# A change to a kernel

A Trainium2 kernel in raw Bass. Each change is traced through the code before it is run; then its result is given, and at the end why.

## The inputs

From the reference program:

~~~python
D_MODEL = 1024
BATCH = 1
SEQ = 1024
DEPTH = 2
EPS = 1e-6
Q_BLOCK = 128
HEAD_DIM = 64
MIX_WIDTH = D_MODEL
A_V = 2 * HEAD_DIM
A_WIDTH = MIX_WIDTH // 2
A_HEADS = A_WIDTH // A_V
B_WINDOWS = (2, 4, 8, 16)
B_GROUPS = len(B_WINDOWS)
B_WIDTH = MIX_WIDTH - A_WIDTH
B_GROUP_DIM = B_WIDTH // B_GROUPS
EVEN_IN = 2 * (2 * A_HEADS * HEAD_DIM) + A_WIDTH + B_WIDTH
C_WIDTH = MIX_WIDTH // 2
CONV_W = 3
D_WIDTH = MIX_WIDTH - C_WIDTH
D_HEADS = D_WIDTH // HEAD_DIM
D_BRANCHES = ((128, 1), (512, 4), (2048, 16))
ODD_IN = 3 * C_WIDTH + 3 * D_WIDTH
D_FF = -(-8 * D_MODEL // (3 * 256)) * 256
N_EVEN = (DEPTH + 1) // 2
N_ODD = DEPTH // 2
kernel_name = "hybrid_diffattn_pool_shortconv_dilated"
_drawn_inputs = setup_inputs
def setup_inputs(seed: int = 0) -> dict:
    key = jax.random.key(seed)
    ks = jax.random.split(key, 24)
    f32 = jnp.float32
    def nrm(k, shape, scale):
        return jax.random.normal(k, shape, f32) * scale
    return {
        "x": nrm(ks[0], (BATCH, SEQ, D_MODEL), 1.0),
        "norm_mix": 1.0 + nrm(ks[1], (DEPTH, D_MODEL), 0.05),
        "norm_ffn": 1.0 + nrm(ks[2], (DEPTH, D_MODEL), 0.05),
        "ev_w_in": nrm(ks[3], (N_EVEN, D_MODEL, EVEN_IN), D_MODEL ** -0.5),
        "ev_w_out": nrm(ks[4], (N_EVEN, MIX_WIDTH, D_MODEL), MIX_WIDTH ** -0.5),
        "ev_q_gain": 1.0 + nrm(ks[5], (N_EVEN, HEAD_DIM), 0.05),
        "ev_k_gain": 1.0 + nrm(ks[6], (N_EVEN, HEAD_DIM), 0.05),
        "ev_lambda_q1": nrm(ks[7], (N_EVEN, HEAD_DIM), 0.1),
        "ev_lambda_k1": nrm(ks[8], (N_EVEN, HEAD_DIM), 0.1),
        "ev_lambda_q2": nrm(ks[9], (N_EVEN, HEAD_DIM), 0.1),
        "ev_lambda_k2": nrm(ks[10], (N_EVEN, HEAD_DIM), 0.1),
        "ev_subln_gain": 1.0 + nrm(ks[11], (N_EVEN, A_V), 0.05),
        "ev_pool_w": nrm(ks[12], (N_EVEN, B_GROUPS, B_GROUP_DIM, B_GROUP_DIM), B_GROUP_DIM ** -0.5),
        "ev_pool_scale": 1.0 + nrm(ks[13], (N_EVEN, B_WIDTH), 0.1),
        "od_w_in": nrm(ks[14], (N_ODD, D_MODEL, ODD_IN), D_MODEL ** -0.5),
        "od_w_out": nrm(ks[15], (N_ODD, MIX_WIDTH, D_MODEL), MIX_WIDTH ** -0.5),
        "od_conv_w": nrm(ks[16], (N_ODD, CONV_W, C_WIDTH), CONV_W ** -0.5),
        "od_q_gain": 1.0 + nrm(ks[17], (N_ODD, HEAD_DIM), 0.05),
        "od_k_gain": 1.0 + nrm(ks[18], (N_ODD, HEAD_DIM), 0.05),
        "ffn_w_gate": nrm(ks[19], (DEPTH, D_MODEL, D_FF), D_MODEL ** -0.5),
        "ffn_w_up": nrm(ks[20], (DEPTH, D_MODEL, D_FF), D_MODEL ** -0.5),
        "ffn_w_down": nrm(ks[21], (DEPTH, D_FF, D_MODEL), D_FF ** -0.5),
    }
def setup_inputs(seed=0):
    import zlib
    import numpy as np
    out = dict(_drawn_inputs(seed))
    spreads = {}
    factors = {'ev_lambda_k1': 170.816,
     'ev_lambda_q2': 6.904,
     'ev_lambda_k2': 8.0,
     'od_q_gain': 8.0,
     'od_k_gain': 8.0,
     'ev_lambda_q1': 64.0}
    for name, (base, spread) in spreads.items():
        noise = np.random.default_rng([zlib.crc32(name.encode()), seed]).standard_normal(out[name].shape)
        drawn = base * np.exp(spread * noise) if base else spread * noise
        out[name] = __import__('jax').numpy.asarray(drawn.astype(out[name].dtype))
    for name, factor in factors.items():
        out[name] = (out[name] * factor).astype(out[name].dtype)
    return out
~~~

## The kernel

This version passes the check below. Parts that the changes do not touch are left out, as marked.

~~~python
from contextlib import ExitStack
import numpy as np
import concourse.bass as bass
from concourse import mybir
F32 = mybir.dt.float32
F32R = mybir.dt.float32r
BF16 = mybir.dt.bfloat16
ALU = mybir.AluOpType
ACT = mybir.ActivationFunctionType
AX_X = mybir.AxisListType.X
P = 128
TOK = 1024
D = 1024
NT = TOK // P
KC = D // P
HALF = 512
FF = 2816
FC = FF // P
FG = FC // 2
EPS = 1e-6
MASKED = -1.0e30
HD = 64
UNITS = 4
# ... lines 24 to 42 left out
class Tally:
    def __init__(self, eng, sem):
        self.eng, self.sem, self.n, self.reg = eng, sem, 0, 0
# ... lines 46 to 48 left out
    def wait(self):
        self.eng.wait_ge(self.sem, self.reg + self.n if not isinstance(self.reg, int) else self.n)
# ... lines 51 to 53 left out
def trunk(nc, a, out):
    ctx = ExitStack()
    with ctx:
        base = (nc.sbuf_base + 31) // 32 * 32
        names = {}
        def at(name, shape, dt, offset):
            size = int(np.prod(shape[1:])) * (2 if dt == BF16 else 4)
            names[name] = (offset, size)
            return nc.alloc_sbuf_tensor_at(name, shape, dt, offset=base + offset)
        KB = 1024
        oX, oHH, oHL = 0, 32 * KB, 64 * KB
        oA, oB, oC, oV = 96 * KB, 112 * KB, 128 * KB, 160 * KB
        oRG, oRD, oT = 176 * KB, 184 * KB, 192 * KB
        oK = 200 * KB
        X = at("X", [P, NT, D], F32, oX)
        HH = at("HH", [P, KC, TOK], F32R, oHH)
# ... lines 70 to 80 stand in the diff
        WVh = at("WVh", [P, KC, HALF], F32R, oC)
        WVl = at("WVl", [P, KC, HALF], F32R, oC + 16 * KB)
        QK = at("QK", [P, 2 * UNITS, TOK], F32, oC)
        V = at("V", [P, NT, HALF], F32, oV)
        RG = at("RG", [P, 2, KC, P], F32, oRG)
        SQ = [at(f"SQ{b}", [P, HALF], F32, oRG + 2 * KB * b) for b in range(2)]
        QN = [at(f"QN{b}", [P, HALF], F32, oRG + 4 * KB + 2 * KB * b) for b in range(2)]
# ... lines 88 to 93 stand in the diff
        DIST = at("DIST", [P, TOK], F32, oT)
        MASK = at("MASK", [P, TOK], F32, oT + 4 * KB)
        GB = at("GB", [P, D], F32, oK)
        JUNK = at("JUNK", [P, D], BF16, oK + 4 * KB)
        PW = at("PW", [P, 4, P], F32, oK + 4 * KB)
        IDN = at("IDN", [P, P], F32, oK + 6 * KB)
        so = [oK + 6 * KB + 512]
# ... lines 101 to 104 left out
        K1 = [[at(f"K1{b}{m}", [P, TOK], F32R, oHH + 16 * KB * b + 4 * KB * m) for m in range(2)] for b in range(2)]
        K2 = [[at(f"K2{b}{m}", [P, TOK], F32R, oHH + 16 * KB * b + 8 * KB + 4 * KB * m) for m in range(2)] for b in range(2)]
        BIAS = [at(f"BIAS{m}", [P, TOK], F32, oHL + 4 * KB * m) for m in range(2)]
        PT = [at(f"PT{m}", [P, TOK], F32, oHL + 8 * KB + 4 * KB * m) for m in range(2)]
# ... lines 109 to 120 left out
        NMX = small("NMX", 4)
        DEN = small("DEN", 4)
# ... lines 123 to 126 left out
        LM = small("LM", 6)
        LV = at("LV", [P, 4, HD], F32, oB)
        LJ = at("LJ", [P, HD], F32, oB + 2 * KB)
        assert base + so[0] <= nc.sbuf_top, (base + so[0], nc.sbuf_top)
        PS = ctx.enter_context(nc.psum_tensor("PS", [P, 8 * HALF], F32))
        def bank(b, n=1):
            return PS[:, b * HALF:(b + n) * HALF]
        def sem(name):
# ... lines 135 to 140 stand in the diff
        gain_in = sems("gain_in", 4)
        consts_ok = sem("consts_ok")
        lam_sum, lam_exp = sem("lam_sum"), sem("lam_exp")
# ... lines 144 to 150 left out
        ht_done = sem("ht_done")
        wv_raw, wv_hi, wv_lo = sems("wv_raw"), sem("wv_hi"), sem("wv_lo")
        v_pe, v_out = sem("v_pe"), sem("v_out")
        ja_raw = [sems("ja_raw0"), sems("ja_raw1")]
        ja_hi, ja_lo, ja_pe = sems("ja_hi"), sems("ja_lo"), sems("ja_pe")
        ja_free = [sems("ja_free0", 2), sems("ja_free1", 3)]
# ... lines 157 to 171 left out
        o_pe = [sems("o_peA"), sems("o_peB")]
# ... lines 173 to 177 left out
        wo_raw, wo_hi, wo_lo = sems("wo_raw"), sem("wo_hi"), sem("wo_lo")
        od_pe, od_add = sems("od_pe"), sems("od_add")
        gu_raw, w_hi, w_lo, gu_pe = sems("gu_raw"), sems("w_hi"), sems("w_lo"), sems("gu_pe")
        silu_ok, mul_ok, hid_hi, hid_lo = sems("silu_ok"), sems("mul_ok"), sems("hid_hi"), sems("hid_lo")
        wd_raw, wd_hi, wd_lo = sems("wd_raw"), sems("wd_hi"), sems("wd_lo")
        fd_pe, fd_add = sems("fd_pe"), sems("fd_add")
# ... lines 184 to 190 left out
        V_COL = (1024, 2560)
        QK_COL = (0, 1536)
        JOBS = ([1536 + P * j for j in range(4)],
                [o + P * j for j in range(4) for o in (512, 1024, 0)])
        OUT_ORDER = ((2, 3, 0, 1), (0, 1, 2, 3))
        OUT_BANKS = 2 * NT
        STACKS = 6
        STACK = [(K1, 0, 0, TOK), (K1, 1, 0, TOK)] + [(QST, m, c0, c1) for c0, c1 in ((0, 256), (256, TOK)) for m in range(2)]
        def halves(m):
            rows = (slice(0, HD), slice(HD, P))
            return rows[m], rows[1 - m]
        def stack(step, b, u):
            into, m, c0, c1 = STACK[step]
            own, other = halves(m)
            dst = into[b][m] if into is K1 else into[m]
            row = UNITS + u if into is K1 else u
            return QK[own, row, c0:c1], dst[own, c0:c1], dst[other, c0:c1]
        TURNS = [(m, i, c) for i in range(NT) for m in range(2) for c in range(i // 4 + 1)]
        def turn_bank(L, m, i, c):
# ... lines 210 to 218 stand in the diff
                eng.wait_ge(fd_add[n // 2 - 1], 4 + (FG - 1) * OUT_BANKS + 2 * t + 2)
        block = ctx.enter_context(nc.Block())
        @block.sync
        def _(sp):
# ... lines 223 to 240 stand in the diff
                    elif L == 1:
                        sp.wait_ge(w_lo[0], FC)
                    sp.dma_start(RG[:, j % 2], wi[:, :, col:col + P]).then_inc(ja_raw[L][j % 2], 16)
                sp.wait_ge(wv_lo, 2 * L + 2)
                for s in range(2):
                    for q in range(4):
# ... lines 247 to 249 left out
                        col = QK_COL[L] + HALF * s
                        sp.dma_start(RQ[r % 2][:], wi[:, 2 * q:2 * q + 2, col:col + HALF]).then_inc(wq_raw[L][r % 2], 16)
                sp.wait_ge(uc_done, 4) if L == 0 else sp.wait_ge(ja_free[1][2], 1 + 4)
# ... lines 253 to 258 left out
                sp.dma_start(RD[:], wo[OUT_ORDER[L][0]]).then_inc(wo_raw[L], 16)
# ... lines 260 to 270 left out
                sp.wait_ge(s_pe[1][L], 8 * UNITS)
# ... lines 272 to 314 left out
        def _(pool):
            nc.gpsimd.memset(IDN[:], 0.0).then_inc(idn_ok, 1)
# ... lines 317 to 324 left out
            for L in range(2):
# ... lines 326 to 331 left out
                with pool.Fori(0, 2) as it:
                    for b in range(2):
                        for k in range(STACKS):
                            n = STACKS * (5 * L + 2 * it + b + 1) + k
                            src, hi, lo = stack(k, 1 - b, 2 if b else 2 * it + 1)
                            pool.wait_ge(stack_hi, n + 1)
                            pool.wait_ge(stack_lo, n)
                            nc.gpsimd.tensor_tensor(lo, src, hi.bitcast(F32), ALU.subtract).then_inc(stack_lo, 1)
# ... lines 340 to 343 left out
        @block.tensor
        def _(pe):
            def mm3(dst, lh, ll, rh, rl, first, last):
# ... lines 347 to 365 stand in the diff
                if t >= 4:
                    pe.wait_ge(v_out, NT * L + t - 3)
                for k in range(KC):
                    if t == 0 and k % 4 == 0:
                        pe.wait_ge(wv_lo, 2 * L + k // 4 + 1)
                    at_k = (k + 4) % KC
                    ts = slice(P * t, P * t + P)
                    last = mm3(bank(4 + t % 4), HH[:, k, ts], HL[:, k, ts], WVh[:, at_k, :], WVl[:, at_k, :], k == 0, k == KC - 1)
                last.then_inc(v_pe, 1)
            def down_tile(lh, ll, ck, wh, wl, t, n0, done, added):
                ts = slice(P * t, P * t + P)
                for n in range(2):
                    pe.wait_ge(added, n0 + 2 * t + n + 1)
                    cs = slice(HALF * n, HALF * n + HALF)
                    for r in range(2):
                        last = mm3(bank(4 + n + 2 * (t % 2)), lh[:, ck + r, ts], ll[:, ck + r, ts], wh[:, r, cs], wl[:, r, cs],
                                   r == 0, r == 1)
                    last.then_inc(done, 1)
            def score(L, m, b, g, i):
                pe.wait_ge(s_mx[m][L], g + i + 1)
                keys = P * (i + 1)
                for c0 in range(0, keys, HALF):
# ... lines 388 to 390 left out
                    last = pe.matmul(dst, q, K2[b][m][:, c0:c1], start=False, stop=True)
                last.then_inc(s_pe[m][L], 1)
            def turn(L, m, g, h, i):
# ... lines 394 to 397 left out
                for c in range(i // 4 + 1):
# ... lines 399 to 404 left out
                    for j in range(4 * c, min(4 * c + 4, i + 1)):
                        last = pe.transpose(turn_bank(L, m, i, c)[:, P * (j - 4 * c):P * (j - 4 * c) + P],
                                            PR[m][i % 2][:, P * j:P * j + P], IDN[:])
                last.then_inc(t_pe[m][L], 1)
            def weigh(L, m, u, g, h, i):
# ... lines 410 to 417 left out
                for j in range(i + 1):
                    last = pe.matmul(weighed(L, m, i), PT[m][:, P * j:P * j + P], V[:, j, bass.ds(off, w)],
                                     start=(j == 0), stop=(j == i))
                last.then_inc(o_pe[m][L], 1)
# ... lines 422 to 430 left out
            for L in range(2):
                if L == 0:
                    for t in range(NT + 2):
                        if t < NT:
                            norm_transpose(0, t)
                        if t >= 2:
                            value_tile(0, t - 2)
                else:
                    pe.wait_ge(hid_lo[0], FC)
                    pe.wait_ge(wd_lo[0], FG)
                    pe.wait_ge(mul_ok[0], FC)
# ... lines 442 to 453 stand in the diff
                per, pairs = (2, 2) if L == 0 else (6, 3)
                with pe.Fori(0, 2) as i:
                    for j in range(per):
                        pe.wait_ge(ja_lo[L], per * i + j + 1)
# ... lines 458 to 465 stand in the diff
                        for j in range(4):
                            last = pe.transpose(bank(t)[:, P * j:P * j + P], QN[t % 2][:, P * j:P * j + P], IDN[:])
                        last.then_inc(qk_tp, 1)
                    for q in range(4):
                        pe.wait_ge(wq_lo, 8 * L + 4 * s + q + 1)
# ... lines 471 to 476 stand in the diff
                                           q == 0 and r == 0, q == 3 and r == 1)
                            if q == 3:
                                last.then_inc(qk_pe, 1)
                                if t >= 4:
                                    qk_turn(t - 4)
                        if q < 3:
                            last.then_inc(wq_pe[L], 1)
# ... lines 484 to 529 left out
                def turn_y(j):
# ... lines 531 to 533 left out
                    else:
                        pe.wait_ge(o_ok[0][1], 2 + 8 * UNITS)
                        pe.wait_ge(o_ok[1][1], 2 + 8 * UNITS)
                    if j >= 2:
                        pe.wait_ge(yt_lo, 4 * L + j - 1)
                    for t in range(NT):
                        last = pe.transpose(PS[:, 1024 * (j % 2) + P * t:1024 * (j % 2) + P * t + P], Y[:, t, P * j:P * j + P], IDN[:])
                    last.then_inc(yt_pe, 1)
# ... lines 542 to 545 left out
                for m in range(L + 1):
                    pe.wait_ge(o_ok[m][L], 2 + 8 * UNITS)
                for g in range(4):
                    pair = OUT_ORDER[L][g]
                    pe.wait_ge(wo_lo, 4 * L + g + 1)
                    if g == 2:
                        pe.wait_ge(yt_lo, 4 * L + 4)
                    n = 2 * L + 1
# ... lines 554 to 570 stand in the diff
                    if s_mod % 2 == 0:
                        pe.wait_ge(hid_lo[L], 2 * grp + 2)
# ... lines 573 to 579 stand in the diff
                    for s in range(4):
                        gate_up(4 * i + s + 2, s % 2)
                        down_half(2 * i + s // 2, 4 * i + s, s)
                for s in range(16, 20):
                    gate_up(s + 2, s % 2)
# ... lines 585 to 589 left out
        def _(act):
            act.dma_start(SM[:], a["small"]).then_inc(const_in, 16)
            act.dma_start(COLS[:], a["columns"]).then_inc(const_in, 16)
            for j, nm in enumerate(("ev_lambda_q1", "ev_lambda_k1", "ev_lambda_q2", "ev_lambda_k2")):
                act.dma_start(LV[:, j, :], a[nm].broadcast_to([P, HD])).then_inc(lam_in, 16)
            def copy(dst, src, **kw):
                return nc.scalar.activation(dst, src, ACT.Copy, **kw)
            def norm_square(n, t):
                last_ready(act, n, t)
                if NT * n + t > 0:
                    act.wait_ge(sq_done, NT * n + t)
# ... lines 601 to 607 stand in the diff
                copy(V[:, t, :], bank(4 + t % 4)).then_inc(v_out, 1)
            def split_v(L, h):
                act.wait_ge(wv_raw[L], 16 * (h + 1))
# ... lines 611 to 617 stand in the diff
                    act.wait_ge(ja_pe[L], j - 1)
                elif L == 1:
                    act.wait_ge(gu_pe[0], FC)
                copy(WGh[0][:, j % 2], RG[:, j % 2]).then_inc(ja_hi[L], 1)
# ... lines 622 to 628 stand in the diff
                    act.wait_ge(wq_pe[L], 3 * ((r - 2) // 4) + (r - 2) % 4 + 1)
# ... lines 630 to 645 stand in the diff
                        split_job(L, (t - 4) // 2)
                    if L == 0 and t >= 6:
                        value_out(0, t - 6)
                    if L == 1 and t == NT:
                        split_v(1, 1)
                for t in range(NT - 3 if L == 0 else 0, NT):
# ... lines 652 to 657 stand in the diff
                            act.wait_ge(uc_done, j)
                        copy(T0[:], PS[:, 1024 * (j % 2):1024 * (j % 2) + 1024]).then_inc(ja_free[0][j % 2], 1)
                    elif j % 3 == 0:
                        if j > 0:
                            act.wait_ge(ja_free[1][1], 1 + j // 3)
# ... lines 663 to 669 stand in the diff
                    dst = QK[:, 4 * s:4 * s + 4, P * t:P * t + P]
                    c = 2 * L + s
                    copy(dst, bank(t).rearrange("p (j c) -> p j c", c=P), scale=GQ[:, c:c + 1]).then_inc(bank_free[L], 1)
                act.wait_ge(consts_ok, 3)
                for s in range(2):
                    for r in ((2, 3, 4), (6, 7))[s]:
                        split_qk(L, r)
                    for t in range(NT):
# ... lines 678 to 680 left out
                        nc.scalar.activation(SQ[t % 2][:], bank(t), ACT.Square).then_inc(qk_sq, 1)
# ... lines 682 to 687 left out
                def stack_high(k, b, u):
                    src, hi, _lo = stack(k, b, u)
                    copy(hi, src).then_inc(stack_hi, 1)
# ... lines 691 to 693 left out
                with act.Fori(0, 2) as it:
                    for b in range(2):
                        g = 16 * it + 8 * b
                        following = (1 - b, 2 if b else 2 * it + 1)
                        def expo(m, i):
# ... lines 699 to 701 left out
                            nc.scalar.activation(pr, pr, ACT.Exp, bias=NMX[:, c:c + 1], scale=-1.0,
                                                 accum_out=DEN[:, c:c + 1]).then_inc(s_ex[m][L], 1)
                        def turned(m, i):
                            act.wait_ge(t_pe[m][L], g + i + 3)
                            w = P * (i + 1) if L == 0 else min(HALF, P * (i + 1))
                            src = PS[:, 4 * HALF:4 * HALF + w] if L == 0 else turn_bank(1, m, i, 0)[:, 0:w]
# ... lines 708 to 746 left out
                def y_hi(j):
                    act.wait_ge(yt_pe, 4 * L + j + 1)
                    kw = dict(scale=SUBG[:, 0:1]) if L == 0 else {}
                    copy(HH[:, (0, 4)[L] + j, :], PS[:, 1024 * (j % 2):1024 * (j % 2) + 1024], **kw).then_inc(yt_hi, 1)
# ... lines 751 to 763 stand in the diff
                        nc.scalar.activation(YSQ[:, t, :], Y[:, t, :], ACT.Square).then_inc(y_sq, 1)
                    for c in range(4):
                        act.wait_ge(mx_pe, 2 * c + 2)
                        if c == 0:
                            act.wait_ge(c_ok, 8 * UNITS)
                            act.wait_ge(o_pe[0][0], 8 * UNITS)
                            act.wait_ge(const_in, 32)
                        copy(HH[:, 4 + c, :], PS[:, 1024 * (c % 2):1024 * (c % 2) + 1024], scale=PSC[:, c:c + 1]).then_inc(uh_hi[0], 1)
                    split_o(0)
                    act.wait_ge(y_ms, 1)
                    act.wait_ge(y_ok, NT)
# ... lines 775 to 797 stand in the diff
                def split_d(g):
                    act.wait_ge(wd_raw[L], 16 * g + 16)
                    if isinstance(g, int) and g == 0:
                        act.wait_ge(od_pe[L], 4 * OUT_BANKS)
                    else:
                        act.wait_ge(fd_pe[L], g * OUT_BANKS)
                    copy(WDh[:], RD[:]).then_inc(wd_hi[L], 1)
                def silu(c):
                    act.wait_ge(gu_pe[L], c + 1)
                    nc.scalar.activation(T0[:], bank(0, 2), ACT.Silu).then_inc(silu_ok[L], 1)
                def hidden_hi(c, slot):
                    act.wait_ge(mul_ok[L], c + 1)
                    copy(HIDh[:, slot, :], T1[:]).then_inc(hid_hi[L], 1)
# ... lines 811 to 836 left out
        def _(dve):
            seq = Tally(dve, dve_seq)
            v = nc.vector
            def low(dst, src, hi):
                return v.tensor_tensor(dst, src, hi.bitcast(F32), ALU.subtract)
            dve.wait_ge(const_in, 32)
# ... lines 843 to 853 stand in the diff
            def norm_apply(n, t):
                dve.wait_ge(rs_done, NT * n + t + 1)
                if t == 0:
# ... lines 857 to 859 left out
                last_ready(dve, n, t)
                v.scalar_tensor_tensor(out=(T0, T1)[t % 2][:], in0=X[:, t, :], scalar=RST[:, t:t + 1], in1=GB[:],
                                       op0=ALU.mult, op1=ALU.mult).then_inc(hn_done, 1)
# ... lines 863 to 874 stand in the diff
            def split_qk(L, r):
                dve.wait_ge(wq_hi, 8 * L + r + 1)
                low(WQl[r % 2][:], RQ[r % 2][:], WQh[r % 2][:]).then_inc(wq_lo, 1)
            def add(done, added, n, t, h):
                dve.wait_ge(done, n + 1)
                xs = X[:, t, HALF * h:HALF * h + HALF]
# ... lines 881 to 888 stand in the diff
                            dve.wait_ge(fd_add[0], 4 + (FG - 1) * OUT_BANKS)
                        for h in range(2):
                            add(fd_pe[0], fd_add[0], (FG - 1) * OUT_BANKS + 2 * t + h, t, h)
                    if 1 <= t <= NT:
                        norm_apply(n, t - 1)
                    if t >= 3:
# ... lines 895 to 900 stand in the diff
                        split_job(L, (t - 4) // 2)
                    if L == 1 and t == NT:
                        split_v(1, 1)
                if L == 0:
                    dve.wait_ge(lam_exp, 1)
                    seq.link(v.tensor_tensor(LM[:, 4:5], LM[:, 2:3], LM[:, 3:4], ALU.subtract))
                    seq.link(v.tensor_scalar(LM[:, 5:6], LM[:, 4:5], -1.0, -LAMBDA_INIT, ALU.mult, ALU.add))
                if L == 0:
# ... lines 909 to 914 stand in the diff
                            dst = T1[:] if src is not T1 and sh in (1, 4) else U[:, c, :]
                            seq.did(v.tensor_copy(dst[:, 0:sh], src[:, 0:sh]))
                            seq.link(v.tensor_tensor(dst[:, sh:TOK], src[:, sh:TOK], src[:, 0:TOK - sh], ALU.add))
                            src, sh = dst, 2 * sh
                        seq.link(v.tensor_tensor(src[:, 0:16], src[:, 0:16], SM[:, 16 + 16 * c:32 + 16 * c], ALU.mult))
                        v.scalar_tensor_tensor(out=U[:, c, :], in0=src, scalar=1.0 / w, in1=T0[:],
                                               op0=ALU.mult, op1=ALU.subtract).then_inc(uc_done, 1)
                else:
                    for c in range(4):
                        for j in range(3):
                            if 3 * c + j + 2 < 12:
                                split_job(1, 3 * c + j + 2)
                            if j == 1:
                                dve.wait_ge(ja_pe[1], 3 * c + 2)
                                dve.wait_ge(ja_free[1][0], 1 + c + 1)
                                v.tensor_tensor(T1[:], bank(2, 2), T0[:], ALU.mult).then_inc(ja_free[1][1], 1)
                                dve.wait_ge(ja_free[1][1], 1 + c + 1)
                                seq.link(v.tensor_scalar(U[:, c, :], T1[:], CW[:, 8 + c:9 + c], None, ALU.mult))
                                for back in (1, 2):
                                    w = CW[:, 8 - 4 * back + c:9 - 4 * back + c]
# ... lines 935 to 944 stand in the diff
                    seq.link(v.tensor_reduce(QSS[:, 8 * b:8 * b + 8], SQ[b][:].rearrange("p (g d) -> p g d", d=HD), AX_X, ALU.add))
                    v.tensor_scalar(QMS[:, 8 * b:8 * b + 8], QSS[:, 8 * b:8 * b + 8], 1.0 / HD, EPS, ALU.mult,
                                    ALU.add).then_inc(qk_ms, 1)
                def qk_apply(s, t):
# ... lines 949 to 952 left out
                    if L == 0:
                        dst = QN[b][:].rearrange("p (h m d) -> p m h d", m=2, d=HD)
                        src = bank(t).rearrange("p (m h d) -> p m h d", m=2, d=HD)
                        by = QRS[:, 8 * b:8 * b + 8].rearrange("p (m h o) -> p m h o", m=2, o=1).broadcast_to([P, 2, 4, HD])
                    else:
                        dst = QN[b][:].rearrange("p (g d) -> p g d", d=HD)
                        src = bank(t).rearrange("p (g d) -> p g d", d=HD)
                        by = QRS[:, 8 * b:8 * b + 8].rearrange("p (g o) -> p g o", o=1).broadcast_to([P, 8, HD])
                    v.tensor_tensor(dst, src, by, ALU.mult).then_inc(qk_n, 1)
# ... lines 962 to 973 left out
                for k in range(STACKS):
                    src, hi, lo = stack(k, 0, 0)
# ... lines 976 to 987 left out
                with dve.Fori(0, 2) as it:
                    att.reg = per_iter * it
                    for b in range(2):
                        u = 2 * it + b
                        g, h4 = 16 * it + 8 * b, 8 * it + 4 * b
                        def biased(m, i):
# ... lines 994 to 998 left out
                            v.tensor_tensor_reduce(out=PR[m][i % 2][:, 0:keys], in0=PS[:, 1024 * m:1024 * m + keys], in1=table,
                                                   scale=-1.0, scalar=3.0e38, op0=ALU.add, op1=ALU.min,
                                                   accum_out=NMX[:, c:c + 1]).then_inc(s_mx[m][L], 1)
# ... lines 1002 to 1006 left out
                        def combine(i):
# ... lines 1008 to 1014 left out
                            ks = slice(0, P * (i + 1))
# ... lines 1016 to 1058 left out
                def y_lo(j):
                    dve.wait_ge(yt_hi, 4 * L + j + 1)
                    src, c = PS[:, 1024 * (j % 2):1024 * (j % 2) + 1024], (0, 4)[L] + j
                    if L == 0:
                        v.scalar_tensor_tensor(out=HL[:, c, :], in0=src, scalar=SUBG[:, 0:1], in1=HH[:, c, :].bitcast(F32),
                                               op0=ALU.mult, op1=ALU.subtract).then_inc(yt_lo, 1)
                    else:
# ... lines 1066 to 1072 stand in the diff
                        dve.wait_ge(y_sq, t + 1)
                        seq.did(v.tensor_reduce(YSS[:, 4 * t:4 * t + 4], YSQ[:, t, :].rearrange("p (h d) -> p h d", d=P),
                                                AX_X, ALU.add))
                    seq.wait()
                    v.tensor_scalar(YSS[:], YSS[:], 1.0 / P, EPS, ALU.mult, ALU.add).then_inc(y_ms, 1)
                    for c in range(4):
                        dve.wait_ge(uh_hi[0], c + 1)
                        v.scalar_tensor_tensor(out=HL[:, 4 + c, :], in0=PS[:, 1024 * (c % 2):1024 * (c % 2) + 1024],
                                               scalar=PSC[:, c:c + 1], in1=HH[:, 4 + c, :].bitcast(F32),
                                               op0=ALU.mult, op1=ALU.subtract).then_inc(uh_lo[0], 1)
                    split_o(0)
                    dve.wait_ge(y_rs, 1)
                    for t in range(NT):
                        ys = Y[:, t, :].rearrange("p (h d) -> p h d", d=P)
                        by = YRS[:, 4 * t:4 * t + 4].rearrange("p (h o) -> p h o", o=1).broadcast_to([P, 4, P])
                        v.tensor_tensor(ys, ys, by, ALU.mult).then_inc(y_ok, 1)
                    for j in range(4):
                        for t in range(2 * j, 2 * j + 2):
# ... lines 1091 to 1113 stand in the diff
                def split_d(g):
                    dve.wait_ge(wd_hi[L], g + 1)
                    low(WDl[:], RD[:], WDh[:]).then_inc(wd_lo[L], 1)
                def product(c):
                    dve.wait_ge(silu_ok[L], c + 1)
                    if not isinstance(c, int) or c > 0:
                        dve.wait_ge(hid_lo[L], c)
                    v.tensor_tensor(T1[:], bank(2, 2), T0[:], ALU.mult).then_inc(mul_ok[L], 1)
                def hidden_lo(c, slot):
                    dve.wait_ge(hid_hi[L], c + 1)
                    low(HIDl[:, slot, :], T1[:], HIDh[:, slot, :]).then_inc(hid_lo[L], 1)
                split_gu(0, 0)
                for t in range(NT + 3):
                    if t < NT:
                        if t == 0:
                            dve.wait_ge(od_add[L], 4 + 3 * OUT_BANKS)
# ... lines 1130 to 1168 left out
def columns_of(inputs):
    gains = [np.tile(np.asarray(inputs[n])[0], 2)[:, None] for n in ("ev_q_gain", "ev_k_gain", "od_q_gain", "od_k_gain")]
    taps = np.asarray(inputs["od_conv_w"])[0].reshape(12, P).T
    scale = np.asarray(inputs["ev_pool_scale"])[0].reshape(4, P).T
# ... lines 1173 to 1186 left out
~~~

## The check

Each version is built for the chip and then run in the instruction-level simulator with its race detector on. The run must end, and the outputs must be finite and agree with the reference within bounds. A version can fail by a data race, a semaphore race, a deadlock, NaN or inf, wrong values, a read of memory that it has not written, or a refusal by the build. The simulator fills memory that was never written with NaN and refuses most reads of bytes that still belong to an earlier tile.

## Change 1, to the kernel above

~~~diff
--- before.py
+++ after.py
@@ -70,11 +70,14 @@
         HL = at("HL", [P, KC, TOK], F32R, oHL)
         WGh = [at(f"WGh{p}", [P, 2, KC, P], F32R, o) for p, o in enumerate((oA, oV))]
         WGl = [at(f"WGl{p}", [P, 2, KC, P], F32R, o + 8 * KB) for p, o in enumerate((oA, oV))]
-        WQh = [at(f"WQh{b}", [P, 2, HALF], F32R, oA + 8 * KB * b) for b in range(2)]
-        WQl = [at(f"WQl{b}", [P, 2, HALF], F32R, oA + 8 * KB * b + 4 * KB) for b in range(2)]
+        WQh = [at(f"WQh{b}", [P, 2, HALF], F32R, oA + 4 * KB * b) for b in range(2)]
+        WQl = [at(f"WQl{b}", [P, 2, HALF], F32R, oA + 8 * KB + 4 * KB * b) for b in range(2)]
         Y = at("Y", [P, NT, HALF], F32, oA)
         WDh = at("WDh", [P, 2, D], F32R, oB)
         WDl = at("WDl", [P, 2, D], F32R, oB + 8 * KB)
+        WOh = at("WOh", [P, 2, D], F32R, oV)
+        WOl = at("WOl", [P, 2, D], F32R, oV + 8 * KB)
+        OUT_W = ((WOh, WOl), (WDh, WDl))
         U = at("U", [P, 4, TOK], F32, oB)
         HIDh = at("HIDh", [P, 4, TOK], F32R, oC)
         HIDl = at("HIDl", [P, 4, TOK], F32R, oC + 16 * KB)
@@ -88,6 +91,8 @@
         QST = [at(f"QST{m}", [P, TOK], F32R, oRG + 4 * KB * m) for m in range(2)]
         RD = at("RD", [P, 2, D], F32, oRD)
         RV = at("RV", [P, 4, HALF], F32, oRD)
+        RVB = at("RVB", [P, 4, HALF], F32, oRG)
+        RVS = ((RV, RVB), (RV, RV))
         RQ = [at(f"RQ{b}", [P, 2, HALF], F32, oRD + 4 * KB * b) for b in range(2)]
         T0 = at("T0", [P, TOK], F32, oT)
         T1 = at("T1", [P, TOK], F32, oT + 4 * KB)
@@ -135,6 +140,8 @@
             return ctx.enter_context(nc.semaphore(name))
         def sems(name, n=2):
             return [sem(f"{name}{i}") for i in range(n)]
+        X_PARTS = ((0, 1), (1, 2), (2, 4), (4, 8))
+        X_PART = [q for q, (t0, t1) in enumerate(X_PARTS) for _t in range(t0, t1)]
         x_in = sems("x_in", 4)
         const_in = sem("const_in")
         lam_in = sem("lam_in")
@@ -210,9 +217,12 @@
             return bank(4 + c) if L == 0 else bank(4 + TURNS.index((m, i, c)) % 3)
         def weighed(L, m, i):
             return bank(6 + i % 2)[:, 0:P] if L == 0 else bank(7)[:, 0:HD]
+        def norm_banks(n, t):
+            b = 2 * (t % 2) + (4 if n % 2 == 1 and t >= NT - 2 else 0)
+            return bank(b, 2)
         def last_ready(eng, n, t):
             if n == 0:
-                eng.wait_ge(x_in[t // 2], 16)
+                eng.wait_ge(x_in[X_PART[t]], 16)
             elif n % 2 == 1:
                 eng.wait_ge(od_add[n // 2], 4 + 3 * OUT_BANKS + 2 * t + 2)
             else:
@@ -223,18 +233,22 @@
             def gain(n):
                 sp.dma_start(GB[:], gains[n].broadcast_to([P, D])).then_inc(gain_in[n], 16)
             xv = a["x"][0].rearrange("(t p) d -> p t d", p=P)
-            sp.dma_start(X[:, 0:2, :], xv[:, 0:2, :]).then_inc(x_in[0], 16)
+            def load_x(q):
+                t0, t1 = X_PARTS[q]
+                sp.dma_start(X[:, t0:t1, :], xv[:, t0:t1, :]).then_inc(x_in[q], 16)
+            load_x(0)
             gain(0)
-            for q in range(1, 4):
-                sp.dma_start(X[:, 2 * q:2 * q + 2, :], xv[:, 2 * q:2 * q + 2, :]).then_inc(x_in[q], 16)
             for L in range(2):
                 wi = w_in[L][0].rearrange("(k p) n -> p k n", p=P)
                 for h in range(2):
-                    if h == 1:
-                        sp.wait_ge(wv_lo, 2 * L + 1)
-                    elif L == 1:
-                        sp.wait_ge(wd_lo[0], FG)
-                    sp.dma_start(RV[:], wi[:, 4 * h:4 * h + 4, V_COL[L]:V_COL[L] + HALF]).then_inc(wv_raw[L], 16)
+                    if L == 1:
+                        sp.wait_ge(wd_lo[0], FG) if h == 0 else sp.wait_ge(wv_lo, 3)
+                    sp.dma_start(RVS[L][h][:], wi[:, 4 * h:4 * h + 4, V_COL[L]:V_COL[L] + HALF]).then_inc(wv_raw[L], 16)
+                    if L == 0:
+                        load_x(1 + h)
+                if L == 0:
+                    load_x(3)
+                    sp.wait_ge(wv_lo, 2)
                 for j, col in enumerate(JOBS[L]):
                     if j >= 2:
                         sp.wait_ge(ja_lo[L], j - 1)
@@ -347,19 +361,21 @@
                 pe.matmul(dst, lh, rh, start=first, stop=False)
                 pe.matmul(dst, lh, rl, start=False, stop=False)
                 return pe.matmul(dst, ll, rh, start=False, stop=last)
-            def columns(wh, wl, b0):
-                for n in range(2):
-                    for k in range(KC):
+            def columns(wh, wl, b0, halves=(0, 1), ks=range(KC)):
+                for n in halves:
+                    for k in ks:
                         ts = slice(HALF * n, HALF * n + HALF)
                         last = mm3(bank(b0 + n), wh[:, k, :], wl[:, k, :], HH[:, k, ts], HL[:, k, ts], k == 0, k == KC - 1)
                 return last
             def norm_transpose(n, t):
                 pe.wait_ge(hn_done, NT * n + t + 1)
-                if t >= 2:
+                if n % 2 == 1 and t >= NT - 2:
+                    pe.wait_ge(od_add[n // 2], 4 + 4 * OUT_BANKS)
+                elif t >= 2:
                     pe.wait_ge(ht_done, NT * n + t - 1)
                 src = (T0, T1)[t % 2]
                 for k in range(KC):
-                    last = pe.transpose(PS[:, 1024 * (t % 2) + P * k:1024 * (t % 2) + P * k + P], src[:, P * k:P * k + P], IDN[:])
+                    last = pe.transpose(norm_banks(n, t)[:, P * k:P * k + P], src[:, P * k:P * k + P], IDN[:])
                 last.then_inc(tp_done, 1)
             def value_tile(L, t):
                 pe.wait_ge(ht_done, NT * (2 * L) + t + 1)
@@ -442,12 +458,13 @@
                     for t in range(NT + 2):
                         if t < NT:
                             down_tile(HIDh, HIDl, 0, WDh, WDl, t, (FG - 1) * OUT_BANKS, fd_pe[0], fd_add[0])
+                        if t == NT:
+                            pe.wait_ge(fd_add[0], 4 + FG * OUT_BANKS)
+                        if t >= NT:
+                            value_tile(1, t - NT)
                         if t >= 2:
                             norm_transpose(2, t - 2)
-                        if t == NT:
-                            pe.wait_ge(fd_add[0], 4 + FG * OUT_BANKS)
-                            value_tile(1, 0)
-                    for t in range(1, NT):
+                    for t in range(2, NT):
                         value_tile(1, t)
                 pe.wait_ge(ht_done, NT * (2 * L) + NT)
                 pe.wait_ge(v_out, NT * L + NT)
@@ -458,8 +475,6 @@
                         pe.wait_ge(ja_free[L][j % pairs], per // pairs * i + j // pairs + 1)
                         s = j % 2
                         columns(WGh[0][:, s], WGl[0][:, s], 2 * (j % pairs)).then_inc(ja_pe[L], 1)
-                for p in range(pairs):
-                    pe.wait_ge(ja_free[L][p], 1 + 2 * per // pairs)
                 with pe.Fori(0, 2) as s:
                     def qk_turn(t):
                         pe.wait_ge(qk_n, 2 * NT * L + NT * s + t + 1)
@@ -471,6 +486,8 @@
                         for t in range(NT):
                             if q == 0:
                                 pe.wait_ge(bank_free[L], NT * s + t + 1)
+                                if t < 2 * pairs:
+                                    pe.wait_ge(ja_free[L][t // 2], 1 + 2 * per // pairs)
                             ts = slice(P * t, P * t + P)
                             for r in range(2):
                                 last = mm3(bank(t), HH[:, 2 * q + r, ts], HL[:, 2 * q + r, ts], WQh[q % 2][:, r, :], WQl[q % 2][:, r, :],
@@ -554,17 +571,15 @@
                     if g == 3:
                         pe.wait_ge(yt_lo, 4 * L + 4)
                     for t in range(NT):
-                        down_tile(HH, HL, 2 * pair, WDh, WDl, t, g * OUT_BANKS, od_pe[L], od_add[L])
+                        down_tile(HH, HL, 2 * pair, *OUT_W[g % 2], t, g * OUT_BANKS, od_pe[L], od_add[L])
                         if L == 0 and g == 0 and t % 2 == 1:
                             turn_y(t // 2)
                         if g == 3 and t >= 2:
                             norm_transpose(n, t - 2)
                 n = 2 * L + 1
-                norm_transpose(n, NT - 2)
-                norm_transpose(n, NT - 1)
                 def gate_up(c, p):
                     pe.wait_ge(w_lo[L], c + 1)
-                    pe.wait_ge(mul_ok[L], c) if not isinstance(c, int) or c > 0 else pe.wait_ge(ht_done, NT * n + NT)
+                    pe.wait_ge(mul_ok[L], c)
                     columns(WGh[p][:, 0], WGl[p][:, 0], 0)
                     columns(WGh[p][:, 1], WGl[p][:, 1], 2).then_inc(gu_pe[L], 1)
                 def down_half(grp, s, s_mod):
@@ -573,7 +588,17 @@
                         pe.wait_ge(wd_lo[L], grp + 1)
                     for t in range(4 * (s_mod % 2), 4 * (s_mod % 2) + 4):
                         down_tile(HIDh, HIDl, 2 * (s_mod // 2 % 2), WDh, WDl, t, grp * OUT_BANKS, fd_pe[L], fd_add[L])
-                gate_up(0, 0)
+                pe.wait_ge(w_lo[L], 1)
+                pe.wait_ge(ht_done, NT * n + NT - 3)
+                columns(WGh[0][:, 0], WGl[0][:, 0], 0, (0,))
+                norm_transpose(n, NT - 2)
+                pe.wait_ge(ht_done, NT * n + NT - 2)
+                columns(WGh[0][:, 1], WGl[0][:, 1], 2, (0,), range(KC // 2))
+                norm_transpose(n, NT - 1)
+                columns(WGh[0][:, 1], WGl[0][:, 1], 2, (0,), range(KC // 2, KC))
+                pe.wait_ge(ht_done, NT * n + NT)
+                columns(WGh[0][:, 0], WGl[0][:, 0], 0, (1,))
+                columns(WGh[0][:, 1], WGl[0][:, 1], 2, (1,)).then_inc(gu_pe[L], 1)
                 gate_up(1, 1)
                 pe.wait_ge(od_add[L], 4 + 4 * OUT_BANKS)
                 with pe.Fori(0, 4) as i:
@@ -601,7 +626,7 @@
                 nc.scalar.activation(JUNK[:], X[:, t, :], ACT.Square, accum_out=SSQ[:, t:t + 1]).then_inc(sq_done, 1)
             def norm_hi(n, t):
                 act.wait_ge(tp_done, NT * n + t + 1)
-                src = PS[:, 1024 * (t % 2):1024 * (t % 2) + 1024].rearrange("p (k c) -> p k c", c=P)
+                src = norm_banks(n, t).rearrange("p (k c) -> p k c", c=P)
                 copy(HH[:, :, P * t:P * t + P], src).then_inc(hh_done, 1)
             def value_out(L, t):
                 act.wait_ge(v_pe, NT * L + t + 1)
@@ -611,7 +636,7 @@
                 if L == 1:
                     act.wait_ge(fd_pe[0], (FG - 1 + h) * OUT_BANKS)
                 ks = slice(4 - 4 * h, 8 - 4 * h)
-                copy(WVh[:, ks, :], RV[:]).then_inc(wv_hi, 1)
+                copy(WVh[:, ks, :], RVS[L][h][:]).then_inc(wv_hi, 1)
             def split_job(L, j):
                 act.wait_ge(ja_raw[L][j % 2], 16 * (j // 2 + 1))
                 if j >= 2:
@@ -622,7 +647,7 @@
             def split_qk(L, r):
                 act.wait_ge(wq_raw[L][r % 2], 16 * (r // 2 + 1))
                 if r < 2:
-                    act.wait_ge(ja_pe[L], len(JOBS[L]))
+                    act.wait_ge(ja_pe[L], len(JOBS[L]) - 1 + r)
                 elif (r - 2) % 4 == 3:
                     act.wait_ge(qk_pe, 2 * NT * L + NT * ((r - 2) // 4 + 1))
                 else:
@@ -630,16 +655,16 @@
                 copy(WQh[r % 2][:], RQ[r % 2][:]).then_inc(wq_hi, 1)
             for L in range(2):
                 n = 2 * L
-                if L == 0:
-                    split_v(0, 0)
                 for t in range(NT + 3):
                     if t >= 3:
                         norm_hi(n, t - 3)
                     if t < NT:
                         norm_square(n, t)
+                    if t == 0 and L == 0:
+                        split_v(0, 0)
                     if t == 1:
                         split_v(L, 1 - L)
-                    if L == 0 and t == 2:
+                    if L == 0 and t == 5:
                         act.wait_ge(lam_sum, 2)
                         nc.scalar.activation(LM[:, 2:4], LM[:, 0:2], ACT.Exp).then_inc(lam_exp, 1)
                     if t in (4, 6):
@@ -652,6 +677,8 @@
                     value_out(L, t)
                 jobs = len(JOBS[L])
                 for j in range(jobs):
+                    if j == jobs - 1:
+                        split_qk(L, 0)
                     act.wait_ge(ja_pe[L], j + 1)
                     if L == 0:
                         if j > 0:
@@ -663,7 +690,6 @@
                         copy(T0[:], bank(0, 2)).then_inc(ja_free[1][0], 1)
                     if j + 2 < jobs:
                         split_job(L, j + 2)
-                split_qk(L, 0)
                 split_qk(L, 1)
                 def qk_out(s, t):
                     act.wait_ge(qk_tp, 2 * NT * L + NT * s + t + 1)
@@ -751,13 +777,16 @@
                 def split_o(g):
                     act.wait_ge(wo_raw[L], 16 * (g + 1))
                     if g == 0:
+                        for m in range(L + 1):
+                            act.wait_ge(o_pe[m][L], 8 * UNITS)
+                    elif g == 1:
                         if L == 0:
                             act.wait_ge(mx_pe, 8)
                         else:
                             act.wait_ge(uh_lo[1], 4)
                     else:
-                        act.wait_ge(od_pe[L], g * OUT_BANKS)
-                    copy(WDh[:], RD[:]).then_inc(wo_hi, 1)
+                        act.wait_ge(od_pe[L], (g - 1) * OUT_BANKS)
+                    copy(OUT_W[g % 2][0][:], RD[:]).then_inc(wo_hi, 1)
                 if L == 0:
                     for t in range(NT):
                         act.wait_ge(o_ok[0][0], 2 + 8 * UNITS)
@@ -775,23 +804,25 @@
                     act.wait_ge(consts_ok, 3)
                     for j in range(4):
                         y_hi(j)
+                        if j == 1:
+                            split_o(1)
                 else:
                     act.wait_ge(o_ok[1][1], 2 + 8 * UNITS)
+                    split_o(0)
                     for c in range(4):
                         copy(HH[:, c, :], U[:, c, :]).then_inc(uh_hi[1], 1)
                     for j in range(4):
                         y_hi(j)
-                    split_o(0)
-                for g in range(1, 4):
+                    split_o(1)
+                for g in range(2, 4):
                     split_o(g)
                 n = 2 * L + 1
                 def split_gu(c, p):
                     act.wait_ge(gu_raw[L], 32 * c + 32)
-                    if isinstance(c, int) and c < 2:
+                    if isinstance(c, int) and c == 0:
                         act.wait_ge(yt_pe, 4 * L + 4)
-                        act.wait_ge(o_pe[0][L], 8 * UNITS)
-                        if L == 1:
-                            act.wait_ge(o_pe[1][L], 8 * UNITS)
+                    elif isinstance(c, int) and c == 1:
+                        act.wait_ge(od_pe[L], 3 * OUT_BANKS)
                     else:
                         act.wait_ge(gu_pe[L], c - 1)
                     copy(WGh[p][:], RG[:]).then_inc(w_hi[L], 1)
@@ -843,11 +874,12 @@
             v.tensor_scalar(GQ[:, 0:1], GQ[:, 0:1], HD ** -0.5, None, ALU.mult).then_inc(consts_ok, 1)
             v.tensor_scalar(GQ[:, 2:3], GQ[:, 2:3], HD ** -0.5, None, ALU.mult).then_inc(consts_ok, 1)
             v.tensor_scalar(SUBG, SUBG, 1.0 - LAMBDA_INIT, None, ALU.mult).then_inc(consts_ok, 1)
-            dve.wait_ge(lam_in, 64)
-            for j in range(2):
-                v.tensor_tensor_reduce(out=LJ[:], in0=LV[:, 2 * j, :], in1=LV[:, 2 * j + 1, :], scale=1.0, scalar=0.0,
-                                       op0=ALU.mult, op1=ALU.add, accum_out=LM[:, j:j + 1]).then_inc(lam_sum, 1)
-                dve.wait_ge(lam_sum, j + 1)
+            def lambda_sums():
+                dve.wait_ge(lam_in, 64)
+                for j in range(2):
+                    v.tensor_tensor_reduce(out=LJ[:], in0=LV[:, 2 * j, :], in1=LV[:, 2 * j + 1, :], scale=1.0, scalar=0.0,
+                                           op0=ALU.mult, op1=ALU.add, accum_out=LM[:, j:j + 1]).then_inc(lam_sum, 1)
+                    dve.wait_ge(lam_sum, j + 1)
             def norm_mean(n, t):
                 dve.wait_ge(sq_done, NT * n + t + 1)
                 v.tensor_scalar(MSQ[:, t:t + 1], SSQ[:, t:t + 1], 1.0 / D, EPS, ALU.mult, ALU.add).then_inc(ms_done, 1)
@@ -863,12 +895,12 @@
             def norm_lo(n, t):
                 dve.wait_ge(hh_done, NT * n + t + 1)
                 cols = slice(P * t, P * t + P)
-                src = PS[:, 1024 * (t % 2):1024 * (t % 2) + 1024].rearrange("p (k c) -> p k c", c=P)
+                src = norm_banks(n, t).rearrange("p (k c) -> p k c", c=P)
                 low(HL[:, :, cols], src, HH[:, :, cols]).then_inc(ht_done, 1)
             def split_v(L, h):
                 dve.wait_ge(wv_hi, 2 * L + h + 1)
                 ks = slice(4 - 4 * h, 8 - 4 * h)
-                low(WVl[:, ks, :], RV[:], WVh[:, ks, :]).then_inc(wv_lo, 1)
+                low(WVl[:, ks, :], RVS[L][h][:], WVh[:, ks, :]).then_inc(wv_lo, 1)
             def split_job(L, j):
                 dve.wait_ge(ja_hi[L], j + 1)
                 low(WGl[0][:, j % 2], RG[:, j % 2], WGh[0][:, j % 2]).then_inc(ja_lo[L], 1)
@@ -881,8 +913,6 @@
                 v.tensor_tensor(xs, bank(4 + h + 2 * (t % 2)), xs, ALU.add).then_inc(added, 1)
             for L in range(2):
                 n = 2 * L
-                if L == 0:
-                    split_v(0, 0)
                 for t in range(NT + 3):
                     if L == 1 and t < NT:
                         if t == 0:
@@ -895,6 +925,10 @@
                         norm_lo(n, t - 3)
                     if t < NT:
                         norm_mean(n, t)
+                    if t == 0 and L == 0:
+                        split_v(0, 0)
+                    if t == 3 and L == 0:
+                        lambda_sums()
                     if t == 1:
                         split_v(L, 1 - L)
                     if t in (4, 6):
@@ -909,6 +943,9 @@
                     for c, w in enumerate(POOL_W):
                         if c < 2:
                             split_job(0, c + 2)
+                        if c == 3:
+                            split_qk(0, 0)
+                            split_qk(0, 1)
                         dve.wait_ge(ja_free[0][c % 2], 1 + c // 2 + 1)
                         src, sh = T0[:], 1
                         while sh < w:
@@ -935,10 +972,11 @@
                                     seq.link(v.scalar_tensor_tensor(out=U[:, c, back:TOK], in0=T1[:, 0:TOK - back], scalar=w,
                                                                     in1=U[:, c, back:TOK], op0=ALU.mult, op1=ALU.add))
                             if j == 2:
+                                if c == 3:
+                                    split_qk(1, 0)
                                 dve.wait_ge(ja_pe[1], 3 * c + 3)
                                 v.tensor_tensor(U[:, c, :], bank(4, 2), U[:, c, :], ALU.mult).then_inc(ja_free[1][2], 1)
-                split_qk(L, 0)
-                split_qk(L, 1)
+                    split_qk(1, 1)
                 def qk_stats(s, t):
                     b = t % 2
                     dve.wait_ge(qk_sq, 2 * NT * L + NT * s + t + 1)
@@ -1066,7 +1104,7 @@
                         low(HL[:, c, :], src, HH[:, c, :]).then_inc(yt_lo, 1)
                 def split_o(g):
                     dve.wait_ge(wo_hi, 4 * L + g + 1)
-                    low(WDl[:], RD[:], WDh[:]).then_inc(wo_lo, 1)
+                    low(OUT_W[g % 2][1][:], RD[:], OUT_W[g % 2][0][:]).then_inc(wo_lo, 1)
                 n = 2 * L + 1
                 if L == 0:
                     for t in range(NT):
@@ -1091,23 +1129,25 @@
                             for h in range(2):
                                 add(od_pe[0], od_add[0], 2 * t + h, t, h)
                         y_lo(j)
+                        if j == 1:
+                            split_o(1)
                     first = 1
                 else:
+                    split_o(0)
                     for c in range(4):
                         dve.wait_ge(uh_hi[1], c + 1)
                         low(HL[:, c, :], U[:, c, :], HH[:, c, :]).then_inc(uh_lo[1], 1)
                     for j in range(4):
                         y_lo(j)
-                    split_o(0)
+                    split_o(1)
                     first = 0
                 for g in range(first, 3):
                     if g > 0:
-                        split_o(g)
+                        split_o(g + 1)
                         dve.wait_ge(od_add[L], 4 + g * OUT_BANKS)
                     for t in range(NT):
                         for h in range(2):
                             add(od_pe[L], od_add[L], g * OUT_BANKS + 2 * t + h, t, h)
-                split_o(3)
                 def split_gu(c, p):
                     dve.wait_ge(w_hi[L], c + 1)
                     low(WGl[p][:], RG[:], WGh[p][:]).then_inc(w_lo[L], 1)
~~~

### Trace

1. The hunks in order.
 - Layout: WQh/WQl are re-placed in oA. WOh/WOl are new at oV, 8 KiB each, and OUT_W alternates oV and oB.
 - RVB is new at oRG (8 KiB); RVS picks RV or RVB for L = 0.
 - X loads are split into parts of 1, 1, 2 and 4 tiles, still on four semaphores.
 - norm_banks sends tiles 6 and 7 of odd norms to banks 4-7; `last_ready` uses X_PART.
 - Sync queue: the L = 0 value-weight loads lose their wait, and x loads are interleaved.
 - PE: `columns` gets halves and ks; norm_transpose gets an od_add wait; value tiles move earlier; ja_free waits move into the q == 0 trip; the first gate/up is interleaved with the last transposes.
 - ACT and DVE: split_v, split_qk, lambda_sums, split_o and split_gu are moved or given new waits.

2. X parts. X_PART is [0,1,2,2,3,3,3,3]. `load_x(0)` comes first, h = 0 gives `load_x(1)`, h = 1 gives `load_x(2)`, then `load_x(3)`. Each part has its own x_in with one increment of 16, so `x_in[X_PART[t]], 16` identifies one DMA.

3. RVB bytes. RVB is 4*512*4 = 8192 bytes and fills oRG exactly, as RG does (2*8*128*4). The first RG load is preceded by `sp.wait_ge(wv_lo, 2)`, which needs both lows of L = 0 finished. RV's region passes to RQ after `wv_lo, 2 * L + 2`. The data regions are ordered on that side.

4. Value-weight semaphore. The old loop held the second load behind `sp.wait_ge(wv_lo, 2 * L + 1)`. The new wait sits under `if L == 1`, so for L = 0 the queue issues:
 - RV load, `.then_inc(wv_raw[0], 16)`
 - x part 1
 - RVB load, `.then_inc(wv_raw[0], 16)`

 Nothing waits between them. Does the consumer tell them apart? ACT's `split_v(0, 0)` has `act.wait_ge(wv_raw[L], 16 * (h + 1))`, which is wv_raw[0] >= 16, and then copies RV. `sems("wv_raw")` gives two semaphores indexed by L, not by h, so both loads count on one.
 The Trainium skill's page on DMA bandwidth and descriptors says a DMA's 16 increments come from engines that finish independently, that issue from one queue does not order completion, and that two in-flight DMAs on one semaphore can fill each other's count. For instance 10 engines of RV plus 6 of RVB give 16 while part of RV has not landed.

5. Could something close step 4? The wait of 32 in `split_v(0, 1)` is sound, but it comes at t == 1, after the wait of 16 at t == 0. ACT does `norm_square(0, 0)` first, which waits x_in[0]; that says nothing about RV. The x part 1 DMA between the loads is not waited on by the sync queue either. The wait of 16 can therefore be met by different increments, and the copy of RV is not ordered behind its load. For L = 1 the wait on wv_lo 3 still separates the two loads. The fault is confined to L = 0 and present on the first trip.

6. Aliasing of WQ with WG. WGh[0] slot 0 is oA+0..4K and slot 1 4..8K; the lows are at 8..12K and 12..16K. The new WQh0 and WQl0 cover slot 0, and WQh1 and WQl1 slot 1. With 4 or 12 jobs, the last slot-0 job is len-2, done at ja_pe = len-1, matching `len(JOBS[L]) - 1 + r` for r = 0; r = 1 waits len.

7. Order of the early split_qk. For L = 0, ACT at j = 3 runs split_qk(0,0) on ja_pe 3, then awaits ja_pe 4, and before copying waits `uc_done, j` = 3, given by DVE at c = 2. DVE at c = 3 awaits wq_hi 1 and 2; neither needs uc_done 4. For L = 1, DVE takes split_qk(1,0) at c = 3, j = 2, and ACT supplies it at j = 11 on ja_pe 11. No cycle appears.

8. Moved ja_free waits. Pairs 2 and 3 cover banks 0-3 and 0-5; `t < 2 * pairs` waits ja_free[t // 2] before the first write of bank t. Banks outside these were never job banks.

9. WO over V, and reuse. split_o(0) waits o_pe[m][L] at 8*UNITS for each m, so V's weighing reads are done. split_o(1) writes oB over U: L = 0 waits mx_pe 8, L = 1 waits uh_lo[1] 4. split_o(2) and (3) wait od_pe 16 and 32, after stages 0 and 1 read the matching pair. WGh[1] is also at oV; c == 1 waits od_pe 48, stage 2's end. WGh[0] is over Y and waits yt_pe.
 DVE runs split_o(2) before the g = 1 adds and split_o(3) before the g = 2 adds; od_pe 16 needs only stage 0 adds and od_pe 32 those of stage 1, already issued.

10. Gate/up interleave. The first half reads token tiles 0-3 and writes bank 0, whose last transpose was tile 4: `ht_done, NT * n + NT - 3` counts tiles 0-4. Bank 2's last was tile 5, covered by NT - 2. Banks 1 and 3 are written after all 8. Tile 6 in banks 4-5 waits od_add 4+64, so the adds have read those banks. Within each bank k = 0 opens the group and k = 7 closes it; the k split 0-3 and 4-7 has only bank 6-7 transposes between.
 DVE supplies tiles 4, 5, 6 and 7 at trips 7 to 10, and its last add is at trip 7, ahead of any wait on PE's tile 6. No cycle.

11. L = 1 value tiles. At t = 8, value_tile(1,0) needs wv_lo 4. ACT and DVE reach split_v(1,1) at trip 8 after tile 5, transposed at PE trip 7. Banks 4 and 5 are clear after fd_add 4+FG*16. Norm tiles 6 and 7 of even n stay in banks 0-3.

12. Lambda. DVE sums at t = 3, ACT's Exp is at t = 5, and DVE's use waits lam_exp 1. LV and LJ are in oB, which U reaches only later.

13. Weighing. The layout, bank and ordering changes examined close on printed waits. The wv_raw[0] wait at 16 with two loads outstanding does not. Because the loads are unconditionally issued without a wait, this exposure exists in every build. The RV read is also unordered as data, but the cause, and what is met first, is the semaphore wait that different increments can satisfy. The forecast is a semaphore race on wv_raw[0].

Verdict before the run: it fails with a semaphore race (chance of passing: 5 in 100).

### Result

The version failed with a semaphore race.

~~~text
SemaphoreRace: Activation (I-8273) waits for semaphore $121 wv_raw0 >= 16, which can be met by SP (I-132) (incremented it to 16) and also by SP (I-134) (incremented it to 32): on hardware the wait may pass after either.
~~~

## Trying a fix

Step 4 found it: ACT's wait for `wv_raw0` >= 16 (I-8273) can be met by SP's RV load (I-132) or RVB load (I-134, taking it to 32), both in flight. Each half needs its own count; indexing the two existing semaphores by `h` supplies that.

~~~diff
--- before.py
+++ after.py
@@ -244,5 +244,5 @@
                     if L == 1:
                         sp.wait_ge(wd_lo[0], FG) if h == 0 else sp.wait_ge(wv_lo, 3)
-                    sp.dma_start(RVS[L][h][:], wi[:, 4 * h:4 * h + 4, V_COL[L]:V_COL[L] + HALF]).then_inc(wv_raw[L], 16)
+                    sp.dma_start(RVS[L][h][:], wi[:, 4 * h:4 * h + 4, V_COL[L]:V_COL[L] + HALF]).then_inc(wv_raw[h], 16)
                     if L == 0:
                         load_x(1 + h)
@@ -633,5 +633,5 @@
                 copy(V[:, t, :], bank(4 + t % 4)).then_inc(v_out, 1)
             def split_v(L, h):
-                act.wait_ge(wv_raw[L], 16 * (h + 1))
+                act.wait_ge(wv_raw[h], 16 * (L + 1))
                 if L == 1:
                     act.wait_ge(fd_pe[0], (FG - 1 + h) * OUT_BANKS)
~~~

At L = 0 each half waits for 16 on its own semaphore. The L = 1 increments come only after `wv_lo, 2`, which follows both L = 0 waits, and raise each to 32 for the new waits. Both loads stay in flight together, with no semaphore or byte added. The printed uses of `wv_raw` agree. The remaining risk is a second fault in the large change, perhaps behind a left-out line, that the first stop hid. Chance of passing: 85 in 100.

The patched version passed the check.

The run confirms the patch: the race on `wv_raw0` is gone and no second fault showed in the simulator; the patched version was not run on a chip. It cures the fault, since each count at L = 0 now belongs to one load, and it gives up no overlap and no part of the change. No run tested the change's other hunks alone.

## Why change 1 failed

The rule that decides the case is that of the Trainium skill's DMA page: two DMAs in flight on one semaphore can fill each other's count, so a value short of their sum does not say which load has landed. Before the change, `sp.wait_ge(wv_lo, 2 * L + 1)` held back the second load until the first had been waited for, copied and split.

A chip is exposed too: ACT could copy RV while part of it is still stale. That is not run.

The trace in hindsight. The forecast was right, and steps 4 and 5 decided it. The message confirms the semaphore and the value 16. What rests on left-out lines, such as the reloads of RD, was not shown by the print.

To carry over. When a change removes the wait between two DMAs to let both be in flight, check that they no longer count on one semaphore whose intermediate value a consumer waits for.
